# A change to a kernel

A Trainium2 kernel in Tile for eight cores. Each change is traced through the code before it is run; then its result is given, and at the end why.

## The inputs

From the reference program:

~~~python
D_MODEL = 1024
BATCH = 1
SEQ = 1024
DEPTH = 1
D_MIX = D_MODEL
D_FOX = D_MIX // 2
D_RET = D_MIX - D_FOX
FOX_HEADS = 8
FOX_HEAD_DIM = D_FOX // FOX_HEADS
RET_HEADS = 4
RET_HEAD_DIM = D_RET // RET_HEADS
D_FF = 2816
BLOCK_Q = 128
RET_CHUNK = 128
ROPE_BASE = 10000.0
LN_EPS = 1e-5
N_MOD = 9
DEEPNORM_ALPHA = (2.0 * DEPTH) ** 0.25
DEEPNORM_BETA = (8.0 * DEPTH) ** -0.25
FFN_RES_WEIGHT = 0.5
SPLITS = [D_FOX, 2 * D_FOX, 3 * D_FOX, 3 * D_FOX + FOX_HEADS,
          3 * D_FOX + FOX_HEADS + D_RET, 3 * D_FOX + FOX_HEADS + 2 * D_RET,
          3 * D_FOX + FOX_HEADS + 3 * D_RET]
D_IN_PROJ = 3 * D_FOX + FOX_HEADS + 4 * D_RET
kernel_name = "fox_retnet_hymba_macaron_deepnorm_adaln"
_first_inputs = setup_float32
_narrow_inputs = setup_float32
~~~

The reference program's inputs, by name, type and shape, before any split over the cores:

~~~text
x: bfloat16 [1, 1024, 1024]
c: bfloat16 [1, 1024]
w_ada: bfloat16 [1, 1024, 9216]
b_ada: bfloat16 [1, 9216]
ffn1_w_gate: bfloat16 [1, 1024, 2816]
ffn1_w_up: bfloat16 [1, 1024, 2816]
ffn1_w_down: bfloat16 [1, 2816, 1024]
ln1_g: bfloat16 [1, 1024]
ln1_b: bfloat16 [1, 1024]
w_in: bfloat16 [1, 1024, 3592]
fox_b_f: bfloat16 [1, 8]
ret_gn_g: bfloat16 [1, 512]
ret_gn_b: bfloat16 [1, 512]
w_o: bfloat16 [1, 1024, 1024]
ln2_g: bfloat16 [1, 1024]
ln2_b: bfloat16 [1, 1024]
ffn2_w_gate: bfloat16 [1, 1024, 2816]
ffn2_w_up: bfloat16 [1, 1024, 2816]
ffn2_w_down: bfloat16 [1, 2816, 1024]
ln3_g: bfloat16 [1, 1024]
ln3_b: bfloat16 [1, 1024]
~~~

## The kernel

This version passes the check below. Parts that the changes do not touch are left out, as marked.

~~~python
from contextlib import ExitStack
from itertools import islice
import numpy as np
import ml_dtypes
from concourse import bass, mybir
from concourse.libnrt import (
    PhysicalAddress,
    get_dma_mask_from_physical,
    logical_to_physical_core_id,
)
BF = mybir.dt.bfloat16
F32 = mybir.dt.float32
# ... lines 13 to 16 left out
D = 1024
P = 128
KT = 8
FF = 1408
MT = 11
# ... lines 22 to 25 left out
FCH = [(0, 256), (256, 384), (640, 384), (1024, 384)]
# ... lines 27 to 34 left out
def input_shard_spec():
    ax = ("core_a", "core_b", "hbm")
    return {
        "c": (None, ax),
        "w_ada": (None, ax, None),
# ... lines 40 to 96 left out
def phys_of_rank(arm, rank):
    base = arm.logical - arm.logical % 8
    return logical_to_physical_core_id(base + rank, arm.node_id_4, trn_type="TRN2")
# ... lines 100 to 114 left out
def pair_send(tc, cc, out, in_, sem):
    for arm in tc.SwitchCoreId([POOL], n=128):
# ... lines 117 to 119 left out
        cc.remote_dma_fused(
            [
                bass.RemoteDMATransfer(
                    dma_engine_mask=mask,
                    src=in_,
                    dst=bass.Dst(out, rid=p.rid, pnc=p.pnc, write_sem=sem.sem),
# ... lines 126 to 128 left out
def group_send(tc, cc, in_, sem, ranks_of, slot_of, per):
    for arm in tc.SwitchCoreId([POOL], n=256):
# ... lines 131 to 134 left out
        for r in members:
            pa = PhysicalAddress.from_phys(phys_of_rank(arm, r))
            tr.append(
                bass.RemoteDMATransfer(
                    dma_engine_mask=engines_for(arm, rank, members, r, per),
                    src=in_,
                    dst=bass.Dst(out, rid=pa.rid, pnc=pa.pnc, write_sem=sem.sem),
# ... lines 142 to 144 left out
def kernel(tc, ins, outs):
# ... lines 146 to 148 left out
    g = pid // 2
    hp = pid % 2
    cst_d = nc.inline_tensor(const_table(), name="cst_tab")
    step_d = nc.inline_tensor(step_table(), name="step_tab")
    tab_d = nc.inline_tensor(core_table(), name="core_tab")
    def after(later, earlier):
        tc.add_manual_dep(
            later.ins,
            earlier.ins.name,
            mybir.DependencyInfo(mybir.DependencyClass.Sync, mybir.DependencyReason.DATA),
            reason="paced load",
        )
    with ExitStack() as es:
        sb = es.enter_context(tc.sbuf_pool(name="sb", bufs=1))
        wp = es.enter_context(tc.sbuf_pool(name="wp", bufs=1))
# ... lines 164 to 171 stand in the diff
            pe_last[0] = nc.tensor.matmul(*a, **k)
        def turn_pe(*a, **k):
            pe_last[0] = nc.tensor.transpose(*a, **k)
        zero = sb.tile([P, 512], BF, name="zero", tag="mix")
# ... lines 176 to 182 stand in the diff
                nc.tensor.matmul(o, still[0][:, 0:P], still[0], start=True, stop=True)
        def recv_after(inst):
            if not ordered[0]:
                after(inst, pe_last[0])
        rm = [rp.tile([P, 8, n], F32, name=f"rm{n}") for n in (16, 24, 32)]
        rpr = [[rp.tile([P, D], BF, name=f"rpr{s}{b}") for b in range(2)] for s in range(2)]
        rpr.append(rpr[0])
        rpk = [rp.tile([P, 4, PKW], BF, name=f"rpk{b}") for b in range(2)]
        rst = [rp.tile([P, 4, 256], BF, name=f"rst{b}") for b in range(2)]
        finall = rp.tile([P, 8, D], BF, name="finall")
        adab = finall[:].rearrange("p a b -> p (a b)")
        shared = [t[:] for t in rm] + [t[:] for r in rpr[:2] for t in r] + [t[:] for t in rpk + rst] + [finall[:]]
        cc = es.enter_context(
            tc.collective(replica_groups=[list(range(8))], shared_outs=shared, sems=24)
# ... lines 197 to 199 left out
        def sem():
            return sems.pop(0)
        paced = []
        hold = [None]
        def wload(out_, in_, lag=2):
            i = nc.sync.dma_start(out=out_, in_=in_)
            if hold[0] is not None:
                after(i, hold[0])
                hold[0] = None
            elif len(paced) >= lag:
                after(i, paced[-lag])
            paced.append(i)
            return i
# ... lines 213 to 216 left out
        nc.sync.dma_start(out=cin[:], in_=ins["c"][0, :].unsqueeze(1))
        ada = sb.tile([P, 2048], BF, name="ada", tag="ff")
        nc.sync.dma_start(out=ada[:], in_=ins["w_ada"][0, :, 0:2048])
# ... lines 220 to 225 left out
        nc.scalar.dma_start(out=vrow[:], in_=ins["b_ada"][0, :].rearrange("(a b) -> a b", b=P))
        lrow = sb.tile([32, P], BF, name="lrow")
        xr = [sb.tile([P, D], BF, name=f"xr{b}", tag=f"xa{b}") for b in range(2)]
        row = [g * 128, (7 - g) * 128]
        for b in range(2):
            nc.sync.dma_start(out=xr[b][:], in_=ins["x"][0, bass.ds(row[b], 128), :])
# ... lines 232 to 237 left out
        def small_loads():
            for j, n in enumerate(("ln1_g", "ln1_b", "ln2_g", "ln2_b")):
                nc.sync.dma_start(
                    out=lrow[8 * j : 8 * j + 8, :], in_=ins[n][0, :].rearrange("(a b) -> a b", b=P)
                )
            nc.sync.dma_start(out=tab[:], in_=tab_d[bass.ds(pid, 1), :, :].squeeze(0))
            nc.sync.dma_start(
                out=step[:].rearrange("p a b -> p (a b)"),
                in_=step_d[bass.ds(pid, 1), :].squeeze(0).partition_broadcast(P),
            )
            nc.sync.dma_start(out=gnb[:, 0, :], in_=ins["ret_gn_g"][0, :].partition_broadcast(P))
            nc.sync.dma_start(out=gnb[:, 1, :], in_=ins["ret_gn_b"][0, :].partition_broadcast(P))
            nc.sync.dma_start(out=bfc[:], in_=ins["fox_b_f"][0, bass.ds(hp * 4, 4)].partition_broadcast(P))
        still_late = cst[:, 0:388]
        def gu_tile(i):
            return wp.tile([P, 2, KT, FCH[i][1]], BF, name=f"gu{i}", tag=f"gu{i}")
        def load_gu(tag, t, i, parts=(0, 1)):
            c0, cs = FCH[i]
            for j in parts:
                n = ("gate", "up")[j]
                src = ins[f"{tag}_w_{n}"][0, :, c0 : c0 + cs].rearrange("(k p) c -> p k c", p=P)
                wload(t[:, j, :, :], src)
        def lk(gu, j, k, m):
            c = m * P
            for (c0, cs), w in zip(FCH, [gu[i] for i in range(4)]):
                if c0 <= c < c0 + cs:
                    return w[:, j, k, c - c0 : c - c0 + P]
        def load_dn(tag, n):
            d = wp.tile([P, MT, 512], BF, name=f"dw{n}", tag=f"dw{n}")
            src = ins[f"{tag}_w_down"][0, :, n * 512 : n * 512 + 512].rearrange("(m p) c -> p m c", p=P)
            for m0, m1 in ((0, 6), (6, 11)):
                wload(d[:, m0:m1, :], src[:, m0:m1, :])
            return d
        brow = {}
        def load_brow(q):
            for n in ("g", "b"):
                t = sb.tile([P, D], BF, name=f"br{q}{n}", tag=f"br{q % 2}{n}")
                wload(t[:], ins[f"ln{q}_{n}"][0, :].partition_broadcast(P))
                brow[q, n] = t
        gu1 = [gu_tile(i) for i in range(4)]
        load_gu("ffn1", gu1[0], 0, parts=(0,))
# ... lines 279 to 281 left out
        def ada_mm(q, src):
            n = c0s[q + 1] - c0s[q]
            p = mm("p_ada_mm")
            for j in range(n):
                mmul(p[:, j : j + 1], src[:, j * P : (j + 1) * P], cact[:], start=True, stop=True)
            t = sb.tile([P, n], F32, name=f"adap{q}")
            cp = nc.vector.tensor_copy(t[:], p[:, 0:n])
            s = sem()
            group_send(tc, cc, t[:], s, lambda r: list(range(8)), lambda r: rm[q][:, r, :], 2)
            cc.wait_inc(s, 16, acquire=[rm[q][:]])
            return cp
        def ada_sum(q):
            c0, c1 = c0s[q], c0s[q + 1]
            recv_after(
                nc.vector.tensor_reduce(mod[:, c0:c1], rm[q][:].rearrange("p r f -> p f r"), axis=AX.X, op=ALU.add)
            )
            nc.vector.tensor_tensor(mod[:, c0:c1], mod[:, c0:c1], vcol[:, c0:c1], ALU.add)
            if q:
                nc.vector.tensor_copy(modb[:, c0:c1], mod[:, c0:c1])
# ... lines 301 to 303 left out
        def gate_rows(q, c0, scale):
            t = sb.tile([P, D], BF, name=f"gb{q}", tag=f"gb{q % 2}")
            for n in range(2):
                p = mm("p_gate_rows")
                for k in range(4):
                    col = c0 + n * 4 + k
# ... lines 310 to 319 left out
            a = sb.tile([P, 8], F32, name=f"lnA{q}")
            b = sb.tile([P, 8], F32, name=f"lnB{q}")
            s_ = sb.tile([P, 8], F32, name=f"lnS{q}")
            nc.vector.tensor_scalar(s_[:], mod[:, sc : sc + 8], 1.0, None, ALU.add)
            nc.vector.tensor_tensor(a[:], s_[:], vcol[:, lg : lg + 8], ALU.mult)
            nc.vector.tensor_tensor(b[:], s_[:], vcol[:, lg + 8 : lg + 16], ALU.mult)
            nc.vector.tensor_tensor(b[:], b[:], mod[:, sh : sh + 8], ALU.add)
            AB[q] = (a, b)
        spin(8)
        cp0 = ada_mm(0, ada)
        hold[0] = cp0
        load_gu("ffn1", gu1[0], 0, parts=(1,))
        for i in range(1, 4):
            load_gu("ffn1", gu1[i], i)
# ... lines 334 to 341 stand in the diff
            for k in range(KT):
                turn_pe(p[:, k, :], xr[b][:, k * P : (k + 1) * P], ident)
            (nc.vector.tensor_copy if b == 0 else nc.scalar.copy)(xT[:, :, b * P : (b + 1) * P], p[:])
        vp = mm("p_vrow", BF, [P, 1024])
        turn_pe(vp[:, 0:72], vrow[:], ident[0:72, 0:72])
        spin(7)
        nc.scalar.copy(vcol[:, 0:72], vp[:, 0:72])
        ada_sum(0)
        sc1 = sb.tile([P, 8], F32, name="sc1")
        nc.vector.tensor_scalar(sc1[:], mod[:, 8:16], 1.0, None, ALU.add)
        hT1 = sb.tile([P, KT, 256], BF, name="hT1", tag="hh")
        for k in range(KT):
            if k % 4 != 3:
                nc.vector.tensor_scalar(
                    hT1[:, k, :], xT[:, k, :], sc1[:, k : k + 1], mod[:, k : k + 1], ALU.mult, ALU.add
                )
            else:
                nc.scalar.activation(
                    hT1[:, k, :], xT[:, k, :], ACTF.Identity, bias=mod[:, k : k + 1], scale=sc1[:, k : k + 1]
                )
        diag = sb.tile([P, 10, P], BF, name="diag")
        nc.gpsimd.memset(adab[:, 7168:8192], 0.0)
        for c in range(10):
            nc.gpsimd.tensor_scalar(diag[:, c, :], ident, tab[:, 268 + c : 269 + c], None, ALU.mult)
        lfx = []
        for b in range(2):
            t = sb.tile([P, 2, 4, 32], BF, name=f"lfx{b}")
            nc.gpsimd.memset(t[:], 0.0)
            lfx.append(t)
        ff1 = sb.tile([P, MT, 256], BF, name="ff1", tag="ff")
        for m in range(9):
            p = mm("p_ln_cols")
            for j in range(2):
                for k in range(KT):
# ... lines 376 to 382 stand in the diff
            p = mm("p_gate_up")
            for i in range(nm):
                for j in range(2):
                    for k in range(KT):
                        mmul(
                            p[:, (j * nm + i) * P : (j * nm + i + 1) * P],
                            lk(gu, j, k, m0 + i),
                            hT[:, k, b * P : (b + 1) * P],
                            start=k == 0,
# ... lines 392 to 400 stand in the diff
                nc.scalar.activation(t[:, 0:w], p[:, 0:w], ACTF.Silu)
            nc.vector.tensor_tensor(
                ff[:, m0 : m0 + nm, b * P : (b + 1) * P],
                t[:, 0:w].rearrange("p (a b) -> p a b", a=nm),
                p[:, w : 2 * w].rearrange("p (a b) -> p a b", a=nm),
                ALU.mult,
            )
        gate_up(gu1, hT1, ff1, 0, 9, 2, False)
        ada_mm(1, adab[:, 0:3072])
        wi = ins["w_in"][0, :, :].rearrange("(k p) c -> p k c", p=P)
        WIN = (
            (((1024, 256), (1536, 4)), 260),
            (((0, 256), (512, 256)), 512),
# ... lines 414 to 427 stand in the diff
                for g_ in list(gens):
                    if next(g_, gens) is gens:
                        gens.remove(g_)
        mhalf = sb.tile([P, 2], F32, name="mhalf")
        nc.gpsimd.memset(mhalf[:], -0.5)
        mark = sb.tile([P, 1], F32, name="mark")
        def marker():
            return nc.gpsimd.memset(mark[:], 0.0)
# ... lines 436 to 452 stand in the diff
                self.last = nc.vector.tensor_tensor(self.s[:, sl], self.p[n][:], gb[self.stage][:, sl], ALU.mult)
                sm = sem()
                pair_send(tc, cc, self.rv[:, sl], self.s[:, sl], sm)
                cc.wait_inc(sm, 16, acquire=[self.rv[:, sl]])
            def part(self, n, nmm, lhs, rhs):
                self.mm(n, nmm, lhs, rhs)
                self.send(n)
            def resid_add(self, n, eng):
                sl = slice(n * 512, (n + 1) * 512)
                eng.tensor_tensor(self.y[:, sl], self.resid[:, sl], self.s[:, sl], ALU.add)
                self.own.append(n)
            def half_norm(self, n):
                sl = slice(n * 512, (n + 1) * 512)
                if n not in self.own:
                    self.resid_add(n, nc.vector)
                recv_after(nc.vector.tensor_tensor(self.y[:, sl], self.y[:, sl], self.rv[:, sl], ALU.add))
                self.halves.append(n)
                return nc.vector.bn_stats(self.st[:, n, :], self.y[:, sl])
            def norm(self, cols=None):
                weave(self.norm_steps(cols))
                return self.z
            def norm_steps(self, cols=None):
                y, st = self.y, self.st
# ... lines 476 to 489 stand in the diff
                    nc.vector.tensor_scalar(z[:], y[:], ag[:, 0:1], r[:], ALU.subtract, ALU.mult)
                else:
                    nc.vector.scalar_tensor_tensor(
                        z[:], y[:, cols], ag[:, 0:1], brow[3, "g"][:, cols], ALU.subtract, ALU.mult
                    )
                    yield
                    nc.vector.scalar_tensor_tensor(z[:], z[:], r[:], brow[3, "b"][:, cols], ALU.mult, ALU.add)
                yield
        def next_h(q, b, z, hT):
            A, B = AB[q]
            dv, ac = (0, 1, 2, 3), (4, 5, 6, 7)
            pp = {}
            for ks in (dv, ac):
                p = mm("p_next_h", BF, [P, KT, P])
                for k in ks:
                    turn_pe(p[:, k, :], z[:, k * P : (k + 1) * P], ident)
                pp[ks] = p
            for k in dv:
                nc.vector.tensor_scalar(
                    hT[:, k, b * P : (b + 1) * P], pp[dv][:, k, :], A[:, k : k + 1], B[:, k : k + 1], ALU.mult, ALU.add
                )
            for k in ac:
                nc.scalar.activation(
                    hT[:, k, b * P : (b + 1) * P], pp[ac][:, k, :], ACTF.Identity, bias=B[:, k : k + 1], scale=A[:, k : k + 1]
                )
        def affine(dst, z, q, eng=None):
            e = eng or nc.vector
            i = e.tensor_tensor(dst, z[:], brow[q, "g"][:], ALU.mult)
            recv_after(i)
            e.tensor_tensor(dst, dst, brow[q, "b"][:], ALU.add)
            return i
# ... lines 521 to 528 stand in the diff
            ada_sum(1)
            gate_rows(0, 16, 0.5 / ALPHA)
            ln_cols(0, 24, 32, 72)
            R[0].send(0)
        down1(0, 0, False)
        lvp = mm("p_lrow", BF, [P, 1024])
        turn_pe(lvp[:, 0:32], lrow[:], ident[0:32, 0:32])
        nc.scalar.copy(vcol[:, 72:104], lvp[:, 0:32])
# ... lines 537 to 550 stand in the diff
            qT.append(sb.tile([P, 4, P], BF, name=f"qT{b}"))
            rqT.append(sb.tile([P, 2, 2, P], BF, name=f"rqkT{b}"))
            rv.append(sb.tile([P, 256], BF, name=f"rv{b}"))
            rgx.append(sb.tile([P, 256], BF, name=f"rgx{b}"))
            sgs.append(sb.tile([P, 2, 256], BF, name=f"sg{b}"))
        def heads(t, h0):
            return t[:, 0:512].rearrange("p (h k) -> p h k", h=4)[:, h0:4:2, :]
        def vaug(t):
            return t[:, 512:772].rearrange("p (h d) -> p h d", h=4)
        for b in range(2):
            nc.gpsimd.memset(vaug(pk[b])[:, :, 64:65], 1.0)
            for o, h0 in ((96, 0), (32, 1)):
                r = slice(o, o + 32)
                nc.gpsimd.tensor_copy(heads(pk[b], h0)[r], tab[r, 280 + b : 281 + b].unsqueeze(1).to_broadcast([32, 2, P]))
            for o, h0 in ((64, 0), (0, 1)):
                r = slice(o, o + 32)
                nc.gpsimd.tensor_copy(
                    qT[b][r, h0:4:2, :], cst[r, 384 + h0 : 388 : 2].unsqueeze(2).to_broadcast([32, 2, P])
                )
        qrs = [None, None]
        quad = lambda r: [2 * q + r % 2 for q in range(4)]
        def hs(b, k):
            return hT2[:, k, b * P : (b + 1) * P]
        nlfs = [None, None]
        def ip1(b):
# ... lines 576 to 584 stand in the diff
        def ip1b(b):
            nlf = nlfs[b]
            lp = pk[b][:, 772:780].rearrange("p (s h) -> p s h", s=2)
            nc.vector.tensor_copy(lp[:, 0, :], nlf[:])
            nc.vector.tensor_tensor(lp[:, 1, :], nlf[:], lp[:, 0, :], ALU.subtract)
            for a, h0 in ((2, 0), (0, 1)):
                nc.vector.tensor_copy(
                    lfx[b][:, :, a, 0:4].rearrange("p s (h d) -> p s h d", h=2),
                    lp[:, :, h0:4:2].unsqueeze(3).to_broadcast([P, 2, 2, 2]),
                )
        def ip2(b):
            p2 = mm("p_ip2")
            for j in (2, 3, 0, 1):
                for k in range(KT):
                    mmul(
                        p2[:, j * P : (j + 1) * P], wqk[:, k, j * P : (j + 1) * P], hs(b, k), start=k == 0, stop=k == KT - 1
                    )
            for o, h0 in ((0, 0), (64, 1)):
                r = slice(o, o + 64)
                nc.scalar.copy(heads(pk[b], h0)[r], p2[r, 256:512].rearrange("p (a b) -> p a b", a=2))
            for o, h0 in ((0, 0), (64, 1)):
                r = slice(o, o + 64)
                nc.scalar.mul(qT[b][r, h0:4:2, :], p2[r, 0:256].rearrange("p (a b) -> p a b", a=2), HD**-0.5)
            if b == 1:
                nc.scalar.activation(warm[:], nlfs[1][:, 0:1], ACTF.Exp)
        def ip2b(b, between=None):
            pkb = pk[b]
            pn = mm("p_ip2b")
            for s in range(2):
# ... lines 614 to 620 stand in the diff
            for o, h0 in ((64, 0), (0, 1)):
                r = slice(o, o + 32)
                nc.vector.scalar_tensor_tensor(
                    heads(pkb, h0)[r],
                    hi[r, :].unsqueeze(1).to_broadcast([32, 2, P]),
                    tab[r, 282:283],
                    pn[r, 0:128].unsqueeze(1).to_broadcast([32, 2, P]),
                    ALU.mult,
                    ALU.add,
                )
            sm = sem()
            group_send(
                tc, cc, pkb[:], sm, quad,
                (lambda r: rpk[0][:, r // 2, :]) if b == 0 else (lambda r: rpk[1][:, 3 - r // 2, :]),
                4,
            )
            cc.wait_inc(sm, 16, acquire=[rpk[b][:]])
# ... lines 638 to 653 stand in the diff
                    qk[:, 2 + hh, :], p3[:, 256 + hh * P : 384 + hh * P], tab[:, 256 + 2 * b + hh : 257 + 2 * b + hh]
# ... lines 655 to 661 stand in the diff
                (nc.gpsimd, "rtp", t2, t1, ALU.add, qr[:, :, 64:128]),
# ... lines 663 to 670 stand in the diff
            qrs[b] = qr
        def ip4(b, part=None):
            p4 = halves("ip4", b, wrv, part)
            if part == 0:
                return
            nc.scalar.copy(rv[b][:], p4[:, 0:256])
            nc.scalar.copy(rgx[b][:], p4[:, 256:512])
        def ip5(b):
            qr = qrs[b]
            pst = mm("p_ip5")
            for hh in range(2):
                mmul(
                    pst[:, hh * P : (hh + 1) * P], qr[:, 2 + hh, :], rv[b][:, hh * P : (hh + 1) * P], start=True, stop=True
                )
            pt = mm("p_ip5", BF, [P, 4, P])
            for j in range(4):
                turn_pe(pt[:, j, :], qr[:, j, :], ident)
            stt = sb.tile([P, 256], BF, name=f"st{b}", tag="stt")
            nc.scalar.copy(stt[:], pst[:, 0:256])
            sm = sem()
            group_send(
                tc, cc, stt[:], sm, quad,
                (lambda r: rst[0][:, r // 2, :]) if b == 0 else (lambda r: rst[1][:, 3 - r // 2, :]),
                4,
            )
            cc.wait_inc(sm, 16, acquire=[rst[b][:]])
# ... lines 697 to 707 stand in the diff
                nc.gpsimd.tensor_tensor(t[:], t[:], rgx[b][:], ALU.mult)
                nc.gpsimd.tensor_tensor(sg[:], t[:], rgx[b][:], ALU.add)
            nc.gpsimd.tensor_tensor(sgs[b][:, 0, :], sg[:], gnb[:, 0, :], ALU.mult)
            nc.gpsimd.tensor_tensor(sgs[b][:, 1, :], sg[:], gnb[:, 1, :], ALU.mult)
        mixs, mixT = {}, {}
        slots = [[(0, c) for c in range(3)], [(0, c) for c in range(4)] + [(1, c) for c in range(3)]]
        runs = [[(0, 3, 0)], [(0, 4, 0), (4, 3, 1)]]
        class Att:
            def __init__(self, b):
                self.b = b
                self.ns = len(slots[b])
                self.sp, self.nm, self.pe, self.pT = {}, {}, {}, {}
                self.po = None
            def bias(self):
                b, ns = self.b, self.ns
                pt = mm("p_bias")
                for j in range(ns):
                    t, s_ = slots[b][j]
                    for s in range(2):
                        for o in (32, 96):
                            mmul(
                                pt[o : o + 32, 0:4],
                                step[:, 3 * b + j, :],
                                rpk[t][:, s_, 772 + 4 * s : 776 + 4 * s],
# ... lines 732 to 740 stand in the diff
                    recv_after(
                        nc.vector.tensor_scalar(bo[r], pt[r, 0:4], -1.0, tab[r, 278 + b : 279 + b], ALU.mult, ALU.add)
                    )
                yield
                for r, _ in parts:
                    nc.vector.tensor_copy(bh[r], bo[r])
                yield
                for r, _ in parts:
                    nc.vector.scalar_tensor_tensor(bm[r], bh[r], tab[r, 283:284], bo[r], ALU.mult, ALU.add)
                yield
                for r, h0 in parts:
                    nc.vector.tensor_copy(qT[b][r, h0:4:2, :], bm[r, h0:4:2].unsqueeze(2).to_broadcast([32, 2, P]))
            def score(self, h):
# ... lines 754 to 760 stand in the diff
                mmul(o, qT[b][kr, h, :], pk[b][kr, hb], start=False, stop=False)
                mmul(o, qT[b][nr, h, :], pk[b][nr, hb], start=False, stop=True)
                for s0, n, t in runs[b]:
                    mmul(sp[:, s0 : s0 + n, :], qT[b][:, h, :], rpk[t][:, 0:n, hb], start=True, stop=True)
# ... lines 765 to 784 stand in the diff
                cp(pT[:, 0 : ns + 1, :], ptp[:, 0 : ns + 1, :])
                self.pT[h] = pT
# ... lines 787 to 793 stand in the diff
                        if c == ns
                        else rpk[slots[b][c][0]][:, slots[b][c][1], 512 + h * 65 : 577 + h * 65]
                    )
                    mmul(
                        self.po[:, h * 65 : (h + 1) * 65], self.pT[h][:, c, :], v, start=c == 0, stop=c == ns
# ... lines 799 to 805 stand in the diff
                    mixs[b][:, 0:256].rearrange("p (h d) -> p h d", h=4),
                    po[:, :, 0:64],
                    den[:].unsqueeze(2).to_broadcast([P, 4, 64]),
                    ALU.mult,
                )
        sTs, states = [None, None], [None, None]
        def ret_state(b, between=None):
            sl = slots[b]
            psS = mm("p_ret_state")
            for c, (t, s_) in enumerate(sl):
                mmul(
                    psS[:, 0:256], diag[:, 3 * b + c, :], rst[t][:, s_, :], start=c == 0, stop=c == len(sl) - 1
                )
            psT = mm("p_ret_state")
            for hh in range(2):
                mmul(
                    psT[:, hh * P : (hh + 1) * P], rqT[b][:, 1, hh, :], rqT[b][:, 0, hh, :], start=True, stop=True
# ... lines 823 to 831 stand in the diff
            sTs[b], states[b] = sT, state
        pros = {}
        def ret_out(b):
            sT, state = sTs[b], states[b]
            pro = mm("p_ret_out")
            for hh in range(2):
                o = pro[:, hh * P : (hh + 1) * P]
                mmul(o, sT[:, hh, :], rv[b][:, hh * P : (hh + 1) * P], start=True, stop=False)
                mmul(o, rqT[b][:, 0, hh, :], state[:, hh, :], start=False, stop=True)
            pros[b] = rm[2][:].rearrange("p a b -> p (a b)")
            nc.scalar.copy(pros[b], pro[:, 0:256])
# ... lines 843 to 864 stand in the diff
                    pro[:, hh * P : (hh + 1) * P],
                    ag[:, hh, 0:1],
                    rs[hh],
                    ALU.subtract,
                    ALU.mult,
                )
            yield
            nc.vector.tensor_tensor(z[:], z[:], sgs[b][:, 0, :], ALU.mult)
            yield
            nc.vector.tensor_tensor(mixs[b][:, 256:512], z[:], sgs[b][:, 1, :], ALU.add)
            yield
        def mix_turn(b):
            mixT[b] = sb.tile([P, 4, P], BF, name=f"mixT{b}", tag="mixT")
            for j in (2, 0):
                p = mm("p_mix_turn", BF, [P, 4, P])
# ... lines 880 to 882 left out
        def mix_out(b):
            r = Red(1, b, x2[b])
            for n in range(2):
                r.part(n, 4, lambda i: mixT[b][:, i, :], lambda i, n: wo[:, i, n * 512 : n * 512 + 512])
            return r
        ip1(0)
        R[1].half_norm(0)
        R[1].half_norm(1)
        ip2(0)
        ip1b(0)
        zB = R[1].norm()
        ip3(0, 0)
        ip2b(0)
        ip3(0, 1)
# ... lines 897 to 902 stand in the diff
        A_, B_ = Att(0), Att(1)
        still[0] = still_late
        es.enter_context(tc.manual_schedule(engines={PE, SP, DVE, ACT, POOL}))
        ordered[0] = True
        ip1(1)
        ip1b(1)
        ip2(1)
        ip2b(1, lambda: weave(A_.bias()))
        ip3(1, 0)
        hold[0] = pe_last[0]
        load_brow(1)
        wo = wp.tile([P, 4, D], BF, name="wo")
        for j in range(2):
            wload(
                wo[:, 2 * j : 2 * j + 2, :],
                ins["w_o"][0, bass.ds(hp * 256 + 512 * j, 256), :].rearrange("(a p) c -> p a c", p=P),
            )
        gu2 = {}
        def next_gu(i, parts=(0, 1)):
            if i not in gu2:
                gu2[i] = gu_tile(i)
            load_gu("ffn2", gu2[i], i, parts)
# ... lines 925 to 967 left out
        bias = B_.bias()
        next(bias)
        weave(gn, bias)
        affine(x2[0][:], zA, 1, nc.gpsimd)
# ... lines 972 to 981 left out
        RA = mix_out(0)
# ... lines 983 to 1011 left out
        hT3 = sb.tile([P, KT, 256], BF, name="hT3", tag="hh")
        x3 = [sb.tile([P, D], BF, name=f"x3{b}", tag=f"xa{b}") for b in range(2)]
        next_h(1, 0, zAn, hT3)
# ... lines 1015 to 1017 left out
        ff2 = sb.tile([P, MT, 256], BF, name="ff2", tag="ff")
        def gu(b, pair):
            gate_up(gu2, hT3, ff2, b, 2 * pair, min(2, MT - 2 * pair), True)
        gu(0, 0)
        T(7, dve)
        weave(gn)
        gu(0, 1)
        V(7)
        B_.finish()
        gu(0, 2)
# ... lines 1028 to 1034 left out
        gu(0, 3)
        gate_rows(2, 64, 0.25 / ALPHA)
        zA = zAn
        def down(b, between=None):
            r = Red(2, b, x3[b])
            for n in range(2):
                r.part(n, MT, lambda i: ff2[:, i, b * P : (b + 1) * P], lambda i, n: W2[n][:, i, :])
                if n == 0:
                    between(r)
            return r
        hcols = bass.ds(hp * 512, 512)
        def final_mask(arm, rank):
            ph0 = phys_of_rank(arm, 0)
            masks = [get_dma_mask_from_physical(phys_of_rank(arm, r), ph0) & 0xFFFF for r in range(8)]
            far = min(masks, key=lambda m: bin(m).count("1"))
            return far if masks[rank] != 0xFFFF or far == 0xFFFF else 0xFFFF & ~far
        def final(b, z, per_slot=False):
            sms = [sem() for _ in range(4)] if per_slot else [sem()] * 4
            fb = finall[:, 4 * b : 4 * b + 4, :]
            for arm in tc.SwitchCoreId([POOL], n=256):
# ... lines 1055 to 1058 left out
                c0 = rank % 2 * 512
                cc.remote_dma_fused(
                    [
                        bass.RemoteDMATransfer(
                            dma_engine_mask=final_mask(arm, rank),
                            src=z[:],
                            dst=bass.Dst(
                                finall[:, 4 * b + slot, c0 : c0 + 512], rid=pa.rid, pnc=pa.pnc, write_sem=sms[slot].sem
# ... lines 1067 to 1085 left out
        gu(0, 4)
        zB = RB.norm()
        gu(0, 5)
        RA = down(0, lambda r: next_h(1, 1, zB, hT3))
        affine(x3[0][:], zA, 2, nc.gpsimd)
        gu(1, 0)
        gu(1, 1)
        RA.half_norm(0)
        RA.half_norm(1)
        gu(1, 2)
        zA = RA.norm(hcols)
        fA = final(0, zA)
        affine(x3[1][:], zB, 2, nc.gpsimd)
        gu(1, 3)
        gu(1, 4)
        gu(1, 5)
# ... lines 1102 to 1113 left out
~~~

## The check

Each version is built for the chip and then run in the instruction-level simulator with its race detector on. The run must end, and the outputs must be finite and agree with the reference within bounds. A version can fail by a data race, a semaphore race, a deadlock, NaN or inf, wrong values, a read of memory that it has not written, or a refusal by the build. The simulator fills memory that was never written with NaN and refuses most reads of bytes that still belong to an earlier tile. Tile gives a tile its slot at its first write; tiles of one tag take their slots in the order in which the code first writes them, while other ready work may be reordered; a deadlock over slots is found when the kernel is built. The race detector takes semaphore waits and drains, with what follows from them, as order. Queue order serves between TensorE's matmuls and transposes, except in the row-tile case below; on another engine it does not order a compute instruction's write after an earlier compute instruction's read, whatever the distance. It also counts as data races, when nothing orders them, two engines on one PSUM bank and 32-partition quadrant, reads included; two matmuls from different row tiles of one tiling mode into one bank and quadrant; and two Pool instructions in which different Q7 cores both read or both write the same 16 partitions, the cores being counted from each operand's start partition. A wait on an engine's compute instruction covers its earlier compute instructions. Most reads of SBUF or PSUM bytes last written under another tensor's name are refused, padding included.

## Change 1, to the kernel above

~~~diff
--- before.py
+++ after.py
@@ -164,8 +164,23 @@
         rp = es.enter_context(tc.sbuf_pool(name="rp", bufs=1))
         wk = es.enter_context(tc.sbuf_pool(name="wk", bufs=1))
         ps = es.enter_context(tc.psum_pool(name="ps", bufs=1))
-        def mm(name, dt=F32, shape=None):
-            return ps.tile(shape or [P, 512], dt, name=name, tag="mm", bufs=4)
+        turns = {}
+        def wtile(shape, dt, name, tag=None, bufs=1):
+            tag = tag or name
+            turns[tag] = k = turns.get(tag, -1) + 1
+            return wk.tile(shape, dt, name=name, tag=f"{tag}_{k % bufs}", bufs=1)
+        bank_age, bank_pins = [0, 1, 2, 3], {}
+        def mm(name, dt=F32, shape=None, pin=None):
+            i = min((j for j in range(4) if j not in bank_pins.values()), key=lambda j: bank_age[j])
+            bank_age[i] = max(bank_age) + 1
+            if pin:
+                bank_pins[pin] = i
+            return ps.tile(shape or [P, 512], dt, name=name, tag=f"mm{i}", bufs=1)
+        def unpin(pin):
+            bank_age[bank_pins.pop(pin)] = max(bank_age) + 1
+        def score_tile():
+            turns["s"] = k = turns.get("s", -1) + 1
+            return ps.tile([P, 8, P], F32, name="spt", tag=f"s{k % 2}", bufs=1)
         pe_last = [None]
         ordered = [False]
         def mmul(*a, **k):
@@ -176,7 +191,7 @@
         nc.vector.memset(zero[:], 0.0)
         still = [zero[:]]
         def spin(n):
-            t = ps.tile([P, 8, P], F32, name="spt", tag="s", bufs=2)
+            t = score_tile()
             for _ in range(n):
                 w = still[0].shape[-1]
                 o = t[:].rearrange("p a b -> p (a b)")[:, 0:w]
@@ -334,8 +349,6 @@
         wload(adab[:, 0:3072], ins["w_ada"][0, :, 2048:5120])
         small_loads()
         W1 = [load_dn("ffn1", n) for n in range(2)]
-        for c0 in (3072, 5120):
-            wload(adab[:, c0 : c0 + 2048], ins["w_ada"][0, :, c0 + 2048 : c0 + 4096])
         xT = sb.tile([P, KT, 256], BF, name="xT", tag="hx")
         for b in range(2):
             p = mm("p_ln_cols", BF, [P, KT, P])
@@ -376,7 +389,7 @@
                     mmul(
                         p[:, j * 256 : j * 256 + 256], lk(gu1, j, k, m), hT1[:, k, :], start=k == 0, stop=k == KT - 1
                     )
-            t = wk.tile([P, 256], BF, name="sil", bufs=3)
+            t = wtile([P, 256], BF, name="sil", bufs=3)
             nc.scalar.activation(t[:], p[:, 0:256], ACTF.Silu)
             nc.vector.tensor_tensor(ff1[:, m, :], t[:], p[:, 256:512], ALU.mult)
         def gate_up(gu, hT, ff, b, m0, nm, tanh):
@@ -392,9 +405,9 @@
                             stop=k == KT - 1,
                         )
             w = nm * P
-            t = wk.tile([P, 256], BF, name="sil", bufs=3)
+            t = wtile([P, 256], BF, name="sil", bufs=3)
             if tanh:
-                th = wk.tile([P, 256], F32, name="tng", tag="f1k", bufs=4)
+                th = wtile([P, 256], F32, name="tng", tag="f1k", bufs=4)
                 nc.scalar.activation(th[:, 0:w], p[:, 0:w], ACTF.Tanh, scale=0.5)
                 nc.vector.scalar_tensor_tensor(t[:, 0:w], th[:, 0:w], 1.0, p[:, 0:w], ALU.add, ALU.mult)
             else:
@@ -414,14 +427,15 @@
             (((1544, 256), (2056, 256)), 512),
             (((2568, 256), (3080, 256)), 512),
         )
-        def load_win(i):
+        win = {}
+        def load_win(i, j):
             parts, n = WIN[i]
-            t = wp.tile([P, KT, n], BF, name=f"win{i}", tag=f"gu{i}")
-            off = 0
-            for base, w in parts:
-                wload(t[:, :, off : off + w], wi[:, :, bass.ds(hp * w + base, w)], 3)
-                off += w
-            return t
+            if i not in win:
+                win[i] = wp.tile([P, KT, n], BF, name=f"win{i}", tag=f"gu{i}")
+            off, (base, w) = j * parts[0][1], parts[j]
+            wload(win[i][:, :, off : off + w], wi[:, :, bass.ds(hp * w + base, w)], 3)
+        for i, j in ((0, 0), (0, 1), (1, 0)):
+            load_win(i, j)
         def weave(*gens):
             gens = list(gens)
             while gens:
@@ -436,17 +450,18 @@
         class Red:
             def __init__(self, stage, b, resid):
                 self.stage, self.b, self.resid = stage, b, resid
-                self.s = wk.tile([P, D], BF, name="spart", bufs=2)
-                self.y = wk.tile([P, D], BF, name="ysum", bufs=2)
+                self.s = wtile([P, D], BF, name="spart", bufs=2)
+                self.y = wtile([P, D], BF, name="ysum", bufs=2)
                 self.rv = rpr[stage][b]
-                self.st = wk.tile([P, 2, 6], F32, name="bnst", bufs=2)
+                self.st = wtile([P, 2, 6], F32, name="bnst", bufs=2)
                 self.halves, self.own, self.p = [], [], {}
-            def mm(self, n, nmm, lhs, rhs, between=None):
-                p = mm("p_part")
+            def mm(self, n, nmm, lhs, rhs, between=None, at=5):
+                p = mm("p_part", pin=self)
                 for i in range(nmm):
-                    if between and i == nmm // 2:
+                    if between and i == at:
                         between()
                     mmul(p[:], lhs(i), rhs(i, n), start=i == 0, stop=i == nmm - 1)
+                unpin(self)
                 self.p[n] = p
             def send(self, n):
                 sl = slice(n * 512, (n + 1) * 512)
@@ -476,14 +491,14 @@
                 for n in range(2):
                     if n not in self.halves:
                         self.half_norm(n)
-                ag = wk.tile([P, 2], F32, name="bnag", bufs=2)
+                ag = wtile([P, 2], F32, name="bnag", bufs=2)
                 nc.vector.bn_aggr(ag[:], st[:].rearrange("p a b -> p (a b)"))
                 yield
-                r = wk.tile([P, 1], F32, name="rstd", bufs=2)
+                r = wtile([P, 1], F32, name="rstd", bufs=2)
                 nc.gpsimd.tensor_scalar(r[:], ag[:, 1:2], EPS / ALPHA**2, None, ALU.add)
                 nc.gpsimd.tensor_tensor(r[:], r[:], mhalf[:, 0:1], ALU.pow)
                 w = D if cols is None else 512
-                z = wk.tile([P, w], BF, name="zn", bufs=2, tag="zn" if cols is None else "qkraw")
+                z = wtile([P, w], BF, name="zn", bufs=2, tag="zn" if cols is None else "qkraw")
                 self.z = z
                 if cols is None:
                     yield
@@ -521,8 +536,8 @@
         hT2 = sb.tile([P, KT, 256], BF, name="hT2", tag="hx")
         x2 = [sb.tile([P, D], BF, name=f"x2{b}") for b in range(2)]
         R = [Red(0, b, xr[b]) for b in range(2)]
-        def down1(b, n, send=True, between=None):
-            R[b].mm(n, MT, lambda i: ff1[:, i, b * P : (b + 1) * P], lambda i, n: W1[n][:, i, :], between)
+        def down1(b, n, send=True, between=None, at=5):
+            R[b].mm(n, MT, lambda i: ff1[:, i, b * P : (b + 1) * P], lambda i, n: W1[n][:, i, :], between, at)
             if send:
                 R[b].send(n)
         def gates1():
@@ -537,14 +552,16 @@
         gate_up(gu1, hT1, ff1, 1, 9, 2, False)
         down1(0, 1, between=gates1)
         hold[0] = R[0].last
-        wvl, wqk, wrq, wrv = [load_win(i) for i in range(4)]
+        for i, j in ((1, 1), (2, 0), (2, 1), (3, 0), (3, 1)):
+            load_win(i, j)
+        wvl, wqk, wrq, wrv = [win[i] for i in range(4)]
+        for c0 in (3072, 5120):
+            wload(adab[:, c0 : c0 + 2048], ins["w_ada"][0, :, c0 + 2048 : c0 + 4096])
         R[0].half_norm(0)
         R[0].half_norm(1)
         zA = R[0].norm()
         down1(1, 0)
-        down1(1, 1)
-        next_h(0, 0, zA, hT2)
-        ada_mm(2, adab[:, 3072:7168])
+        down1(1, 1, True, lambda: next_h(0, 0, zA, hT2), 9)
         qT, pk, rqT, rv, sgs, rgx = [], [], [], [], [], []
         for b in range(2):
             pk.append(sb.tile([P, PKW], BF, name=f"pk{b}"))
@@ -576,9 +593,9 @@
             p1 = mm("p_ip1")
             for k in range(KT):
                 mmul(p1[:, 0:260], hs(b, k), wvl[:, k, :], start=k == 0, stop=k == KT - 1)
-            xl = wk.tile([P, 4], F32, name="xl")
+            xl = wtile([P, 4], F32, name="xl")
             nc.vector.tensor_tensor(xl[:], p1[:, 256:260], bfc[:], ALU.add)
-            nlf = wk.tile([P, 4], F32, name="nlf")
+            nlf = wtile([P, 4], F32, name="nlf")
             nc.scalar.activation(nlf[:], xl[:], ACTF.Softplus, scale=-1.0)
             nc.scalar.copy(vaug(pk[b])[:, :, 0:64], p1[:, 0:256].rearrange("p (h d) -> p h d", h=4))
             nlfs[b] = nlf
@@ -614,7 +631,7 @@
                 mmul(
                     pn[:, 0:128], lfx[b][:, s, :, :].rearrange("p a b -> p (a b)"), tri, start=s == 0, stop=s == 1
                 )
-            hi = wk.tile([P, P], BF, name="nchi", bufs=2)
+            hi = wtile([P, P], BF, name="nchi", bufs=2)
             nc.vector.tensor_copy(hi[:], pn[:, 0:128])
             if between:
                 between()
@@ -638,16 +655,18 @@
         opened = {}
         def halves(name, b, w, part):
             if part in (0, None):
-                opened[name, b] = mm("p_" + name)
+                opened[name, b] = mm("p_" + name, pin=(name, b))
             p = opened[name, b]
             for k in range(KT) if part is None else range(4 * part, 4 * part + 4):
                 mmul(p[:], hs(b, k), w[:, k, :], start=k == 0, stop=k == KT - 1)
+            if part != 0:
+                unpin((name, b))
             return p
         def ip3(b, part=None):
             p3 = halves("ip3", b, wrq, part)
             if part == 0:
                 return
-            qk = wk.tile([P, 4, P], BF, name="qkraw", bufs=2)
+            qk = wtile([P, 4, P], BF, name="qkraw", bufs=2)
             nc.scalar.copy(qk[:, 0:2, :].rearrange("p a b -> p (a b)"), p3[:, 0:256])
             for hh in range(2):
                 nc.scalar.mul(
@@ -655,7 +674,7 @@
                 )
             cosb = tab[:, b * 128 : b * 128 + 64].unsqueeze(1).to_broadcast([P, 4, 64])
             sinb = tab[:, b * 128 + 64 : b * 128 + 128].unsqueeze(1).to_broadcast([P, 4, 64])
-            qr = wk.tile([P, 4, P], BF, name="qrot", bufs=2)
+            qr = wtile([P, 4, P], BF, name="qrot", bufs=2)
             t1, t2 = qk[:, :, 0:64], qk[:, :, 64:128]
             for eng, tag, u, w, op, o in (
                 (nc.vector, "rtd", t1, t2, ALU.subtract, qr[:, :, 0:64]),
@@ -663,8 +682,8 @@
             ):
                 if b == 1:
                     eng = nc.gpsimd
-                ta = wk.tile([P, 4, 64], F32, name=tag + "a", tag="f1k", bufs=4)
-                tb = wk.tile([P, 4, 64], F32, name=tag + "b", tag="f1k", bufs=4)
+                ta = wtile([P, 4, 64], F32, name=tag + "a", tag="f1k", bufs=4)
+                tb = wtile([P, 4, 64], F32, name=tag + "b", tag="f1k", bufs=4)
                 eng.tensor_tensor(ta[:], u, cosb, ALU.mult)
                 eng.tensor_tensor(tb[:], w, sinb, ALU.mult)
                 eng.tensor_tensor(o, ta[:], tb[:], op)
@@ -697,11 +716,11 @@
             (nc.vector.tensor_copy if b == 0 else nc.scalar.copy)(rqT[b][:].rearrange("p a b c -> p (a b) c"), pt[:])
         tanhs = {}
         def gate_a(b):
-            tanhs[b] = wk.tile([P, 256], F32, name="tnh", tag="f1k", bufs=4)
+            tanhs[b] = wtile([P, 256], F32, name="tnh", tag="f1k", bufs=4)
             recv_after(nc.scalar.activation(tanhs[b][:], rgx[b][:], ACTF.Tanh, scale=0.5))
         def gate_b(b):
             t = tanhs[b]
-            sg = wk.tile([P, 256], BF, name="sgt", bufs=2)
+            sg = wtile([P, 256], BF, name="sgt", bufs=2)
             if b == 0:
                 nc.vector.scalar_tensor_tensor(sg[:], t[:], 1.0, rgx[b][:], ALU.add, ALU.mult)
             else:
@@ -732,9 +751,9 @@
                                 start=j == 0 and s == 0,
                                 stop=j == ns - 1 and s == 1,
                             )
-                bo = wk.tile([P, 4], F32, name="bo", bufs=2)
-                bh = wk.tile([P, 4], BF, name="bh", bufs=2)
-                bm = wk.tile([P, 4], BF, name="bm", bufs=2)
+                bo = wtile([P, 4], F32, name="bo", bufs=2)
+                bh = wtile([P, 4], BF, name="bh", bufs=2)
+                bm = wtile([P, 4], BF, name="bm", bufs=2)
                 parts = [(slice(96, 128), 0), (slice(32, 64), 1)]
                 yield
                 for r, _ in parts:
@@ -754,7 +773,7 @@
                 b, ns = self.b, self.ns
                 ko, no = (64, 0) if h % 2 else (0, 64)
                 kr, nr = slice(ko, ko + 64), slice(no, no + 32)
-                sp = ps.tile([P, 8, P], F32, name="spt", tag="s", bufs=2)
+                sp = score_tile()
                 o = sp[:, ns, :]
                 hb = slice(h * P, (h + 1) * P)
                 mmul(o, ident, trineg, start=True, stop=False)
@@ -765,20 +784,20 @@
                 self.sp[h] = sp
             def top(self, h):
                 ns, sp = self.ns, self.sp[h]
-                nm = wk.tile([P, 1], F32, name="nm", bufs=2)
+                nm = wtile([P, 1], F32, name="nm", bufs=2)
                 nc.vector.tensor_reduce(
                     nm[:], sp[:, 0 : ns + 1, :].rearrange("p c k -> p (c k)"), axis=AX.X, op=ALU.max, negate=True
                 )
                 self.nm[h] = nm
             def expo(self, h):
                 ns, sp, nm = self.ns, self.sp[h], self.nm[h]
-                pe = wk.tile([P, 8, P], BF, name="pexp", bufs=2)
+                pe = wtile([P, 8, P], BF, name="pexp", bufs=2)
                 nc.scalar.activation(pe[:, 0 : ns + 1, :], sp[:, 0 : ns + 1, :], ACTF.Exp, bias=nm[:])
                 self.pe[h] = pe
             def turn(self, h, cp):
                 ns = self.ns
                 pe = self.pe[h]
-                pT = wk.tile([P, 8, P], BF, name="pT", bufs=2)
+                pT = wtile([P, 8, P], BF, name="pT", bufs=2)
                 ptp = mm("p_turn", BF, [P, 8, P])
                 for c in range(ns + 1):
                     turn_pe(ptp[:, c, :], pe[:, c, :], ident)
@@ -787,7 +806,7 @@
             def value(self, h):
                 b, ns = self.b, self.ns
                 if self.po is None:
-                    self.po = mm("p_po")
+                    self.po = mm("p_po", pin=("po", b))
                 for c in range(ns + 1):
                     v = (
                         pk[b][:, 512 + h * 65 : 577 + h * 65]
@@ -799,7 +818,8 @@
                     )
             def finish(self):
                 b, ns = self.b, self.ns
-                den = wk.tile([P, 4], F32, name="den", bufs=2)
+                unpin(("po", b))
+                den = wtile([P, 4], F32, name="den", bufs=2)
                 po = self.po[:, 0:260].rearrange("p (h d) -> p h d", h=4)
                 nc.vector.reciprocal(den[:], po[:, :, 64])
                 nc.vector.tensor_tensor(
@@ -823,9 +843,9 @@
                 )
             if between:
                 between()
-            state = wk.tile([P, 2, P], BF, name="state", bufs=2)
+            state = wtile([P, 2, P], BF, name="state", bufs=2)
             nc.scalar.copy(state[:].rearrange("p a b -> p (a b)"), psS[:, 0:256])
-            sT = wk.tile([P, 2, P], BF, name="sTm", bufs=2)
+            sT = wtile([P, 2, P], BF, name="sTm", bufs=2)
             nc.vector.tensor_tensor(
                 sT[:], psT[:, 0:256].rearrange("p (a b) -> p a b", a=2), tri.unsqueeze(1).to_broadcast([P, 2, P]), ALU.mult
             )
@@ -843,22 +863,22 @@
         def group_norm(b):
             pro = pros[b]
             mixs[b] = sb.tile([P, 512], BF, name=f"mix{b}", tag="mix")
-            ag = wk.tile([P, 2, 2], F32, name="gag", bufs=2)
+            ag = wtile([P, 2, 2], F32, name="gag", bufs=2)
             sts = []
             for hh in range(2):
-                st = wk.tile([P, 6], F32, name="gst", bufs=2)
+                st = wtile([P, 6], F32, name="gst", bufs=2)
                 nc.vector.bn_stats(st[:], pro[:, hh * P : (hh + 1) * P])
                 sts.append(st)
             yield
             for hh in range(2):
                 nc.vector.bn_aggr(ag[:, hh, :], sts[hh][:])
             yield
-            r = wk.tile([P, 2], F32, name="gr", bufs=2)
+            r = wtile([P, 2], F32, name="gr", bufs=2)
             nc.gpsimd.tensor_tensor(r[:], ag[:, :, 1], tab[:, 264 + 2 * b : 266 + 2 * b], ALU.add)
             nc.gpsimd.tensor_tensor(r[:], r[:], mhalf[:], ALU.pow)
             rs = [r[:, 0:1], r[:, 1:2]]
             yield
-            z = wk.tile([P, 256], BF, name="gnz", bufs=2)
+            z = wtile([P, 256], BF, name="gnz", bufs=2)
             for hh in range(2):
                 nc.vector.tensor_scalar(
                     z[:, hh * P : (hh + 1) * P],
@@ -897,6 +917,7 @@
         ip4(0)
         next_h(0, 1, zB, hT2)
         ip5(0)
+        ada_mm(2, adab[:, 3072:7168])
         ada_sum(2)
         ln_cols(1, 48, 56, 88)
         recv_after(nc.vector.tensor_scalar(gnb[:], gnb[:], 0.5, None, ALU.mult))
~~~

### Trace

1. Hunks in order.
- `wtile` gives each work tile a fixed slot tag `{tag}_{k % bufs}`; `mm` fixes one of four PSUM bank tags `mm0..mm3` at trace time by oldest age, with pins; `score_tile` alternates `s0`/`s1`.
- `spin` uses `score_tile`.
- The two loads of `adab[:, 3072:7168]` leave the early queue.
- `sil`, `tng` move to `wtile`.
- `load_win(i, j)` loads half a window; (0,0), (0,1), (1,0) go right after `ada_mm(1, ...)`.
- `Red` tiles move to `wtile`; `Red.mm` pins its bank during its matmuls, then unpins; `between` fires at `i == at`, default 5.
- `bnag`, `rstd`, `zn`/`qkraw` move to `wtile`.
- `down1` passes `at`.
- The remaining `load_win` calls and the two `adab` loads follow `down1(0, 1, ...)`; `next_h(0, 0, ...)` goes inside `down1(1, 1)` at 9; `ada_mm(2, ...)` moves.
- `xl`, `nlf`, `nchi` move; `halves` pins between its parts; rotary, gate, bias, score, softmax, state and group-norm tiles move; `po` is pinned until `finish`.
- `ada_mm(2, ...)` lands after `ip5(0)`.

2. PSUM space. `mm0..mm3` take 4 × 2 KiB. A score tile of [P, 8, P] F32 is 4 KiB per partition, so `s0` and `s1` take 8 KiB. The total is 16 KiB, the eight banks that the Trainium skill gives per partition on its PSUM page. It fits exactly, as four `mm` and two `s` slots did before.

3. Does moving `adab` leave a read ahead of its write? `ada_mm(1, adab[:, 0:3072])` reads only columns loaded by the retained `wload(adab[:, 0:3072], ...)`. Columns 3072:7168 are written by two loads of 2048 (3072 and 5120) after the windows, and `ada_mm(2, adab[:, 3072:7168])` now stands after `ip5(0)`, later in the code. Its result is waited on by `cc.wait_inc(s, 16, acquire=[rm[q][:]])`, traced before `ada_sum(2)`. No gap is found.

4. Early windows. `win0` reuses tag `gu0`, `win1` reuses `gu1`. The gate/up tiles still to be read after this point are those of `gate_up(gu1, hT1, ff1, 1, 9, 2, False)`, with c = 9·128 = 1152 and 10·128 = 1280. `FCH[3]` spans 1024 to 1407, so only `gu3` is read there. `win3` is first written after that call. In `load_win`, `off = j * parts[0][1]`: window 0 gives 0 and 256, widths 256 and 4, total 260; window 1 gives 0 and 256, total 512. The shapes close.

5. Rotation of work tiles: can a fixed slot be reused before its last read in the code? `f1k` has 4 slots. 32 removed `nlf` has one slot: `nlfs[0]` is last read by `ip1b(0)`, ahead of `ip1(1)`. `qkraw` is [P, 4, P] or [P, 512], equal bytes. These printed uses close; some late uses of `f1k` lie in unprinted lines.

6. Banks: which `mm` tiles outlive the pin? In `Red.mm`, `unpin(self)` runs after the matmuls and before `send` reads `self.p[n]`. With `part` the send follows at once, with no `mm` between. The exception is `down1(0, 0, False)`: its send is `R[0].send(0)`, at the end of `gates1`, which runs inside `down1(0, 1, between=gates1)`.

7. Run the allocator from there. Let X be the bank of `R[0].p[0]`, taken with age a. After 11 matmuls, `unpin` sets `bank_age[X]` to a+1, the largest, and X is no longer in `bank_pins`. Call the other banks A, B, C, all with ages below a.
- `lvp = mm("p_lrow", ...)`: the oldest is A; age a+2.
- `gate_up(gu1, hT1, ff1, 1, 9, 2, False)`: one `mm`; the oldest is B; age a+3.
- `down1(0, 1, ...)`: `mm("p_part", pin=self)` takes C; age a+4; C is pinned.
- At i = 5 `between()` calls `gates1`. `ada_sum(1)` shows no `mm` in its printed lines.
- `gate_rows(0, 16, ...)`, n = 0: `p = mm("p_gate_rows")`. Candidates are X (a+1), A (a+2), B (a+3). The minimum is X.
So the new tile carries tag `mmX`, bufs 1, while `p[0]` in the same slot still has an access to come.

8. Can the slot be released first? The release of `p[0]` depends on all its accessors, and the last is in `send`: `nc.vector.tensor_tensor(self.s[:, sl], self.p[n][:], gb[self.stage][:, sl], ALU.mult)` with n = 0, traced after `gate_rows`. That instruction reads `gb[0][:, 0:512]`. The `gb` tile is made in `gate_rows` (`name=f"gb{q}"`), and its first half comes from the n = 0 tile; the statements copying it out are left out, but no other printed line fills `gb`.
The chain is: the first write of the n = 0 gate tile needs slot X; slot X needs the read in `R[0].send(0)`; that read needs `gb[0]`; `gb[0]` needs the n = 0 gate matmuls. It is a closed cycle. Reordering ready work does not help, because none of the four is ready.

9. Did the version before the change have the same cycle? There, tag `mm` had four interchangeable slots. When `p_gate_rows` came, `lvp` had been read by `nc.scalar.copy(vcol[:, 72:104], lvp[:, 0:32])`, so its slot was free and could be taken while `p[0]` kept its own. The change replaces "any free slot" by one named bank, and the age rule picks the one live bank. Bank A, already idle, is younger and so is passed over. The pin would have excluded X, but it is gone by then.

10. Remaining places, briefly. `next_h` inside `down1(1, 1)` at i = 9 takes two banks while one is pinned, and both are read within `next_h`. In `ip3(0, 0)`, `ip2b(0)`, `ip3(0, 1)` the pin holds the open half until the second part, and its reads follow at once. `finish` unpins `po` before its reads are traced, but no `mm` call separates them. None of these closes a cycle in the printed lines.

11. Weighing. The space, window and `adab` moves hold on the printed lines. The bank of `R[0].p[0]` is given to `p_gate_rows` before the send that reads it, and that send needs the gate rows. The cycle does not depend on timing and is a slot cycle of the kind found when the kernel is built. The residual doubt is the unprinted body of `gate_rows` and three lines near `ada_sum`. The forecast is a deadlock over slots at build.

Verdict before the run: it deadlocks (chance of passing: 6 in 100).

### Result

The version deadlocked.

~~~text
concourse.bass_interp.DeadlockException: Deadlock detected!
Tile p_gate_rows_1115 (needed by I-1116, InstMatmult from kernel.py::187) is waiting for a slot of tag 'mm3' of pool 'ps' (bufs=1); all of that tag's slots are held by p_part_1054.
If the tiles on a line above must be live at the same time, raise bufs= for their tag or give some of them another tag.
Core 0, ins I-1117, InstMatmult from kernel.py::187 deadlocked waiting for instruction I-1116, InstMatmult from kernel.py::187 to start in instruction I-1117
Core 0, ins I-1118, InstMatmult from kernel.py::187 deadlocked waiting for instruction I-1117, InstMatmult from kernel.py::187 to start in instruction I-1118
Core 0, ins I-1120, InstActivation from kernel.py::332 deadlocked waiting for instruction I-1118, InstMatmult from kernel.py::187 to complete in instruction I-1120
Core 0, ins I-1120, InstActivation from kernel.py::332 deadlocked waiting for instruction I-1117, InstMatmult from kernel.py::187 to complete in instruction I-1120
Core 0, ins I-1120, InstActivation from kernel.py::332 deadlocked waiting for instruction I-1116, InstMatmult 
~~~

## Trying a fix

Steps 6 to 8 already found this fault: `p_part_1054` is `R[0].p[0]`, bank X is `mm3`, and `p_gate_rows_1115` is the n = 0 gate tile of I-1116. The last line is cut. The pin must last until `send` reads the half, under a key for each half.

~~~diff
--- before.py
+++ after.py
@@ -457,14 +457,14 @@
                 self.halves, self.own, self.p = [], [], {}
             def mm(self, n, nmm, lhs, rhs, between=None, at=5):
-                p = mm("p_part", pin=self)
+                p = mm("p_part", pin=(self, n))
                 for i in range(nmm):
                     if between and i == at:
                         between()
                     mmul(p[:], lhs(i), rhs(i, n), start=i == 0, stop=i == nmm - 1)
-                unpin(self)
                 self.p[n] = p
             def send(self, n):
                 sl = slice(n * 512, (n + 1) * 512)
                 self.last = nc.vector.tensor_tensor(self.s[:, sl], self.p[n][:], gb[self.stage][:, sl], ALU.mult)
+                unpin((self, n))
                 sm = sem()
                 pair_send(tc, cc, self.rv[:, sl], self.s[:, sl], sm)
~~~

Inside `gates1` both halves of `R[0]` are pinned, so two banks remain, and the two gate tiles take A and B, whose readers come earlier in the code. The space total is unchanged. Elsewhere each printed `send` follows its matmuls at once. The remaining risk is a second slot cycle in left-out lines, such as a `between` of `ret_state` that takes several banks, or work tiles under `f1k`. That risk is moderate. Chance of passing: 80 in 100.

The patched version passed the check.

The run confirms that the slot cycle is gone; the patched version was not run on a chip. The patch cures the fault for the check. It adds no wait of its own, and while `gates1` runs it leaves two banks for other tiles. The three edits were tested only together. `pt` of `bias`, read after a `yield`, `pn` of `ip2b`, read again after `between()`, and `psS` and `psT`, read after the place of an optional `between()` in `ret_state`, are still unpinned and could be guarded alike. The risk named for left-out lines was a guess, and it did not show.

## Why change 1 failed

With banks named at trace time and `bufs=1`, a new tile must not get the bank of a live tile whose remaining reader waits, directly or through other instructions, on that new tile. Keeping the bank out of the choice until its last reader is traced is a sufficient guard. The rule follows from Tile's release of a slot only after all accessors of its tile, and from the build's refusal of a cycle of such waits. Before the change, `bufs=4` under one tag let a new tile take any free slot, so no choice at trace time could name the live one.

On a chip. The build stops while the instructions are being ordered, so no program exists and nothing reaches a chip.

The trace in hindsight. The forecast was right. Steps 6 to 8 decided it, and counting the printed `mm` calls from the start makes their bank X `mm3`, the one in the message. Step 9's account of the four interchangeable slots holds. Step 10 is incomplete: it leaves out, among others, the tile of `p_bias`, whose read follows a `yield`, `pn` in `ip2b`, which is read again after `between()`, and `psS` and `psT` in `ret_state`, whose reads stand after the place of an optional `between()`. The patched version pins none of them and passes, so none closes a cycle here. Step 8 inferred who fills `gb` from left-out statements, and step 7 passed over unprinted lines near `ada_sum`; the message settles the second doubt by naming the tile and its holder. It does not print who fills `gb`, but the deadlock and the repair agree with that inference. The passing run also settles that the window, `adab` and space moves of steps 2 to 4 pass the check.

To carry over. When a shared pool tag is replaced by banks chosen at trace time, check for each tile that its bank stays reserved until its last reader is traced, or else that this reader waits on no tile that takes the bank in between, above all where a `between` callback or a yield puts other tiles before that reader.
